# A change to a kernel

A Trainium2 kernel in raw Bass. Each change is traced through the code before it is run; then its result is given, and at the end why.

## The inputs

From the reference program:

~~~python
D_MODEL = 2048
BATCH = 1
SEQ = 256
DEPTH = 1
RET_HEADS = 4
RET_HEAD_DIM = 256
RET_WIDTH = RET_HEADS * RET_HEAD_DIM
RET_CHUNK = 128
RET_ROPE_THETA = 10000.0
MOBA_HEADS = 8
MOBA_HEAD_DIM = 128
MOBA_WIDTH = MOBA_HEADS * MOBA_HEAD_DIM
MOBA_BLOCK = 256
MOBA_TOPK = 3
MOBA_Q_CHUNK = 64
ROPE_THETA = 500000.0
ROT_DIM = MOBA_HEAD_DIM // 4
D_FF = 5632
CONV_WIDTH = 3
EPS = 1e-6
IN_SIZES = (RET_WIDTH, RET_WIDTH, RET_WIDTH, RET_WIDTH,
            MOBA_WIDTH, MOBA_WIDTH, MOBA_WIDTH,
            D_MODEL, D_MODEL)
IN_TOTAL = sum(IN_SIZES)
BRANCH_WIDTH = 1024
N_BRANCH = 3
A_HEADS = 8
A_KV_HEADS = 2
A_HEAD_DIM = 128
A_WIDTH = A_HEADS * A_HEAD_DIM
IDX_HEADS = 16
IDX_DIM = 64
TOPK_MAX = 256
IDX_SCALE = (IDX_DIM ** -0.5) * (IDX_HEADS ** -0.5)
A_SCALE = A_HEAD_DIM ** -0.5
B_HEADS = 8
B_Q_RANK = 512
B_KV_RANK = 256
B_NOPE = 128
B_ROPE = 64
B_QK_DIM = B_NOPE + B_ROPE
B_V = 128
B_WIDTH = B_HEADS * B_V
B_SCALE = B_QK_DIM ** -0.5
ROPE_THETA_2 = 10000.0
def setup_inputs(seed=0):
    out = dict(first_inputs(seed))
    for name, value in second_inputs(seed + 1).items():
        if name != "x":
            out[name + "_2"] = value
    return out
def setup_inputs(seed=0):
    import zlib
    import numpy as np
    out = dict(_drawn_inputs(seed))
    spreads = {}
    factors = {'ret_norm_w': 3.061,
     'conv_b': 6.304,
     'norm_g_2': 5.932,
     'mem_norm_g_2': 8.0,
     'a_q_norm_g_2': 8.0,
     'a_k_norm_g_2': 8.0,
     'b_q_lat_norm_g_2': 8.0,
     'b_kv_lat_norm_g_2': 8.0,
     'b_q_norm_g_2': 8.0,
     'b_k_norm_g_2': 8.0,
     'c_q_norm_g_2': 8.0,
     'c_k_norm_g_2': 8.0}
    for name, (base, spread) in spreads.items():
        noise = np.random.default_rng([zlib.crc32(name.encode()), seed]).standard_normal(out[name].shape)
        drawn = base * np.exp(spread * noise) if base else spread * noise
        out[name] = __import__('jax').numpy.asarray(drawn.astype(out[name].dtype))
    for name, factor in factors.items():
        out[name] = (out[name] * factor).astype(out[name].dtype)
    return out
~~~

## The kernel

This version passes the check below. Parts that the changes do not touch are left out, as marked.

~~~python
from contextlib import ExitStack
import concourse.bass as bass
import numpy as np
from concourse import mybir
F32 = mybir.dt.float32
F32R = mybir.dt.float32r
I32 = mybir.dt.int32
ALU = mybir.AluOpType
ACT = mybir.ActivationFunctionType
AX_X = mybir.AxisListType.X
ds = bass.ds
P = 128
D = 2048
S = 256
T = S // P
FF = 5632
CH = 512
GK = 2
KT = D // P
RING = 4
# ... lines 21 to 25 left out
NCH = D // CH
GD = KT // GK
GW = W // P // GK
# ... lines 29 to 31 left out
CAUS = 3 * P
# ... lines 33 to 43 left out
GROUP0, PROD0 = {}, {}
_g = _n = 0
for _name, _groups, _prods in PHASES:
    GROUP0[_name], PROD0[_name] = _g, _n
    _g, _n = _g + _groups, _n + _prods
GROUPS = _g
MOBA0, RET0, C0, A0, B0, HEADS = 0, 8, 12, 16, 24, 28
PAR = {}
def _columns(table, *widths):
    at = 0
# ... lines 54 to 62 left out
def make_constants():
# ... lines 64 to 72 left out
    for h in range(4):
        lg = np.log1p(-np.exp2(-5.0 - h))
        own = np.where(tri, np.exp(lg * np.maximum(i[:, None] - i[None, :], 0)), 0)
# ... lines 76 to 95 left out
    put("lo", np.tile(low, 4)[:, None])
    put("hi", np.tile(high, 4)[:, None])
# ... lines 98 to 101 left out
class At:
    def __init__(self, base, i=0, per=0):
        self.base, self.i, self.per = base, i, per
    def count(self, k=0):
        return self.base + k + self.i * self.per if self.per else self.base + k
    def slot(self, k):
        return (self.base + k) % RING
    def turn(self, k):
        n = (self.base + k) // RING
        return n + self.i * (self.per // RING) if self.per else n
class Chain:
    def __init__(self, wait, sem):
        self.wait, self.sem, self.total, self.k, self.i, self.per = wait, sem, 0, 0, 0, 0
    def link(self, ins):
        self.k += 1
        ins.then_inc(self.sem, 1)
        self.wait(self.sem, self.total + self.k + self.i * self.per if self.per else self.total + self.k)
# ... lines 119 to 123 left out
    def leave(self, n):
        assert self.k == self.per, (self.k, self.per)
        self.total, self.k, self.i, self.per = self.total + n * self.per, 0, 0, 0
def build(nc, x_in, mem_in, w_stream, params, final_w, pos_pack, constants, out):
    with ExitStack() as ctx:
        def sem(name):
            return ctx.enter_context(nc.semaphore(name))
        START = DMA_SCRATCH + P
        cursor = [START]
        def take(nbytes):
            at = cursor[0]
            cursor[0] += nbytes
            return at
        def sb(name, shape, dt, at):
            return nc.alloc_sbuf_tensor_at(name, shape, dt, offset=at)
        KB = 1024
        at_x, at_ht, at_pa, at_pb, at_u2 = take(16 * KB), take(32 * KB), take(36 * KB), take(16 * KB), take(16 * KB)
        at_u0, at_u1 = take(16 * KB), take(16 * KB)
        X = sb("X", [P, T, D], F32, at_x)
        HT = sb("HT", [P, KT, 2, S], F32R, at_ht)
        PA = sb("PA", [P, T, 4096], F32, at_pa)
        PAC = sb("PAC", [P, 8, T, CH], F32, at_pa)
        PB = sb("PB", [P, T, D], F32, at_pb)
# ... lines 147 to 152 stand in the diff
        MERGED = {"merged1": sb("MERGED1", [P, T, D], F32, at_pb), "merged2": sb("MERGED2", [P, T, D], F32, at_pa + 20 * KB)}
        at_sgx = take(16 * KB)
        SGX = sb("SGX", [P, NCH * T * CH], F32, at_sgx)
        QB = sb("QB", [P, T, 1536], F32, at_pa)
        KVB = sb("KVB", [P, T, 2048], F32, at_u0)
        U = [sb("U0", [P, 8, 2, S], F32R, at_u0), sb("U1", [P, 8, 2, S], F32R, at_u1),
             sb("U2", [P, 8, 2, S], F32R, at_u2)]
        ACTT = sb("ACTT", [P, FT, 2, S], F32R, at_u0)
        FINALW = sb("FINALW", [P, D], F32, at_u0 + 8 * KB)
        FU = sb("FU", [P, FT, S + 2], F32, at_u1)
        FY = sb("FY", [P, FT, S], F32, at_u1 + 4160)
        FA = sb("FA", [P, FT, S], F32, at_pa + 16 * KB)
        FP = sb("FP", [P, FT, S], F32, at_pa + 20 * KB)
        DECAY = sb("DECAY", [P, 4, CAUS], F32, at_u2 + 8 * KB)
# ... lines 167 to 171 left out
        LATT = sb("LATT", [P, 6, 2, S], F32R, at_sgx + 4 * KB)
        SG = {"merge_moba": sb("SG_MOBA", [P, T, CH], F32, at_u2), "merge_c": sb("SG_C", [P, T, CH], F32, at_u2 + 12 * KB),
# ... lines 174 to 181 left out
        SC = sb("SC", [P, 512], F32, at_x + 8 * KB)
        PR = sb("PR", [P, 512], F32, at_x + 10 * KB)
        PT = sb("PT", [P, 512], F32, at_x + 12 * KB)
        OF = sb("OF", [P, T, 256], F32, at_x + 14 * KB)
# ... lines 186 to 202 left out
        RAW = sb("RAW", [P, RING, GK, CH], F32, take(16 * KB))
        WH = sb("WH", [P, RING, GK, CH], F32R, take(16 * KB))
        WL = sb("WL", [P, RING, GK, CH], F32R, take(16 * KB))
# ... lines 206 to 221 left out
        PS = ctx.enter_context(nc.psum_tensor("PS", [P, 8, 512], F32))
# ... lines 223 to 227 left out
        def par(name, k=0, n=1):
            o = k + PAR[name][0]
            return PARAM[:, ds(o, n)]
# ... lines 231 to 235 left out
        IK, IW, KV_LAT, KPE = slice(0, 64), 64, slice(80, 336), slice(336, 400)
        PB_KV, PB_Z, PB_KPE = slice(512, 768), 768, slice(768 + W, 768 + W + 64)
        def rows(dram):
            return dram.rearrange("(t p) d -> p t d", p=P)
        raw_landed = [sem(f"raw_landed{s}") for s in range(RING)]
        hi_split = sem("hi_split")
        lo_split = sem("lo_split")
        group_used = sem("group_used")
        prod_free = sem("prod_free")
# ... lines 245 to 248 left out
        ffn_silu = sem("ffn_silu")
        ffn_prod = sem("ffn_prod")
        ffn_hi = sem("ffn_hi")
        ffn_lo = sem("ffn_lo")
        x_first = [sem(f"x_first{c}") for c in range(NCH)]
# ... lines 254 to 259 stand in the diff
        mem_lo = sem("mem_lo")
        ident_made = sem("ident_made")
        norm_consts = sem("norm_consts")
        x_begun = sem("x_begun")
        half_split = sem("half_split")
        tables_loaded = sem("tables_loaded")
# ... lines 266 to 276 left out
        tr_lo = sem("tr_lo")
# ... lines 278 to 342 left out
        TR = {"h1": 0, "merged1": 16, "h2": 32, "h3": 48, "lat": 64, "merged2": 70}
        BIAS_AT = (3, 5, 8, 11, 13, 15)
        SPLIT_FIRST = (1, 1, 2, 3, 4, 6, 8, 11)
        def pairs_ahead(q):
            return [k for k in range(2 * q + 2 if q else 0, 2 * q + 4) if k < KT]
        PAIRS = 8
        TWOS = PAIRS // 2
        TOPK_AT = 4 * TWOS + 2
# ... lines 351 to 356 stand in the diff
        last_tiles = [12, 13, 14, 15]
        @block.sync
        def _(sp):
            stream = w_stream.rearrange("g p (k n) -> g p k n", k=GK)
            def load(g, g_index, slot):
                sp.dma_start(RAW[:, slot], stream[g_index].rearrange("g p k n -> (g p) k n")).then_inc(raw_landed[slot], 16)
            half = CH // 2
            sp.dma_start(X[:, :, 0:half], rows(x_in)[:, :, 0:half]).then_inc(x_begun, 16)
            sp.dma_start(X[:, :, half:CH], rows(x_in)[:, :, half:CH]).then_inc(x_first[0], 16)
            for g in range(1, RING):
                load(g, ds(g, 1), g)
# ... lines 368 to 377 stand in the diff
        @block.gpsimd
        def _(pool):
            def hold(sem, value):
                pool.wait_ge(sem, value)
                pool.sem_inc(pool_held, 1)
            ch = Chain(hold, pool_chain)
            link = ch.link
            def rstd(n, ready, done_sem, value, ms=MS):
                hold(ready, value)
                link(pool.tensor_tensor(ms[:, 0:n], ms[:, 0:n], con("eps")[:, 0:n], ALU.add))
                ins = pool.tensor_tensor(ms[:, 0:n], ms[:, 0:n], con("half")[:, 0:n], ALU.pow)
                if done_sem is None:
# ... lines 390 to 392 left out
            def rotate(x1, x2, cos, sin, t1, t2, last_sem):
# ... lines 394 to 397 left out
                link(pool.tensor_tensor(x1, x1, t1, ALU.subtract))
                pool.tensor_tensor(x2, x2, t2, ALU.add).then_inc(last_sem, 1)
# ... lines 400 to 450 left out
            hold(head_out, RET0 + 4 + 1)
            hold(pos_loaded, 32)
            with pool.Fori(0, NCH) as i:
                for seg in range(3):
                    hold(dist_used, At(seg + 1, i, 3).count())
                    q = POSB[:, ds(i * 8 + (32 if seg else 0), 8)].unsqueeze(2).broadcast_to([P, 8, P])
                    k = POSB[:, 64 + (P if seg == 2 else 0):64 + (P if seg == 2 else 0) + P].unsqueeze(1).broadcast_to([P, 8, P])
                    pool.tensor_tensor(DI[:], q, k, ALU.subtract).then_inc(dist_ready, 1)
            def low_splits(name, first, end):
                g = At(GROUP0[name])
                for j in range(first + RING, end + RING):
                    hold(hi_split, g.count(j + 1))
                    hold(lo_split, g.count(j))
                    s = g.slot(j)
                    pool.tensor_tensor(WL[:, s], RAW[:, s], WH[:, s].bitcast(F32), ALU.subtract).then_inc(lo_split, 1)
            low_splits("up_ret", GW, POOL_SPLITS)
            rstd(2, norm_ms, norm_rstd, 2, XR[:, 2:4])
            rstd(2, norm_ms, norm_rstd, 3)
# ... lines 469 to 474 stand in the diff
                ch.enter(h, 3)
                hold(qk_tr, At(C0, h, 1).count(1))
                link(pool.tensor_copy(QK[:, 0], PB[:, :, ds(h * 256, 256)]))
                pool.tensor_copy(QK[:, 1], CKV[:, :, ds(h * 256, 256)]).then_inc(qk_raw, 1)
                rstd(4, qk_ms, None, At(0, h, 1).count(1))
# ... lines 480 to 482 left out
            hold(prod_free, 2 + PROD0["b_proj"])
            hold(head_out, C0 + 4 + 1)
            link(pool.tensor_copy(QK[:, 1, :, 0:64], PAC[:, 7, :, IK]))
            pool.tensor_copy(QK[:, 1, :, 64:P], PAC[:, 7, :, IK]).then_inc(idx_fixed, 1)
            with pool.Fori(0, 2) as i:
                for p in range(2):
                    hold(idx_tr, At(1 + p, i, 2).count())
                    src = PAC[:, ds(i + 5, 1), :, 2 * p * P:2 * (p + 1) * P].rearrange("p a t d -> p (a t) d")
                    pool.tensor_copy(QK[:, 0], src).then_inc(idx_fixed, 1)
            def inverse_roots(ms):
                eps, half = [con(n)[:, 0:ms.shape[1] * ms.shape[2]].rearrange("p (t h) -> p t h", t=ms.shape[1])
                             for n in ("eps", "half")]
                link(pool.tensor_tensor(ms, ms, eps, ALU.add))
# ... lines 496 to 540 left out
        def _(pe):
            def group(g, j, body):
                pe.wait_ge(lo_split, g.count(j + 1))
                body(g.slot(j)).then_inc(group_used, 1)
            def rows_product(g, n, j, q, nq, left, cols=CH):
                pair = 2 * (n % 2)
                def body(slot):
                    for kk in range(GK):
                        k = q * GK + kk
                        for t in range(T):
                            hi, lo = left[:, k, 0, t * P:(t + 1) * P], left[:, k, 1, t * P:(t + 1) * P]
                            o = PS[:, pair + t, 0:cols]
                            pe.matmul(o, hi, WH[:, slot, kk, 0:cols], start=k == 0, stop=False)
                            pe.matmul(o, hi, WL[:, slot, kk, 0:cols], start=False, stop=False)
                            ins = pe.matmul(o, lo, WH[:, slot, kk, 0:cols], start=False, stop=k == nq * GK - 1)
                    return ins
                group(g, j, body)
            def product(g, n, j, nq, left, steps=None, before=None, cols=CH):
                pe.wait_ge(prod_free, n.count(1))
# ... lines 560 to 572 left out
            def product_loop(name, iters, parts, steps=None, first=0):
                with pe.Fori(first, iters) as i:
                    products(name, parts, i, steps)
# ... lines 576 to 578 left out
            def transposes(name, src, ks):
                for k in ks:
                    at = TR[name] + k
                    if at >= 4:
                        pe.wait_ge(tr_lo, at - 3)
# ... lines 584 to 586 left out
            def as_it_arrives(name, src):
                def before(q):
# ... lines 589 to 592 left out
                    pe.wait_ge(tr_lo, TR[name] + 2 * q + 2)
# ... lines 594 to 603 left out
            def head_scores(br, H):
                pe.wait_ge(qkt_ready, H.count(1))
                last = len(br["d"]) - 1
                if br is RET:
# ... lines 608 to 612 left out
                    pe.sem_inc(pt_done, 1)
# ... lines 614 to 666 left out
            def first_group():
# ... lines 668 to 685 left out
                ins.then_inc(group_used, 1)
# ... lines 687 to 696 left out
            def moba_step(i, p):
                for r in range(2):
                    H = At(MOBA0 + r, i, 2)
                    if p - 8 * r == 3:
                        pe.wait_ge(qk_tr, H.count(2))
                        pe.sem_inc(qkt_ready, 1)
# ... lines 703 to 708 left out
            def ret_step(i, p):
                H = At(RET0, i, 1)
                st = head_steps(RET, H, lambda s: PA[:, s, ds(i * 256 + 2 * W, 256)], (None, 6, None, 7, None))
                if p == 6:
                    pe.wait_ge(head_out, H.count(1))
                    pe.wait_ge(qk_tr, H.count(2))
                    pe.sem_inc(qkt_ready, 1)
# ... lines 716 to 731 left out
            def out_steps(name, chunks):
                def before(p):
                    if p < GD:
                        pe.wait_ge(tr_lo, TR[name] + 2 * p + 2)
# ... lines 736 to 741 left out
            pe.sem_inc(tr_done, FT * TURNED)
# ... lines 743 to 749 left out
            def ffn_up(g, u, j, before=None):
                bank = 0 if u.base % 2 else 2
                for q in range(GD):
                    if before:
                        before(q)
                    def body(slot):
                        for kk in range(GK):
                            k = q * GK + kk
                            for t in range(T):
                                hi, lo = HT[:, k, 0, t * P:(t + 1) * P], HT[:, k, 1, t * P:(t + 1) * P]
                                o = PS[:, bank + t, :]
                                pe.matmul(o, hi, WH[:, slot, kk, :], start=k == 0, stop=False)
                                pe.matmul(o, hi, WL[:, slot, kk, :], start=False, stop=False)
                                ins = pe.matmul(o, lo, WH[:, slot, kk, :], start=False, stop=k == KT - 1)
                        return ins
                    group(g, j + q, body)
            def ffn_down(g, j, blk, banks, free):
                for c in range(NCH):
                    free(c)
                    for q in range(2):
                        if c == 0:
                            pe.wait_ge(ffn_lo, blk.count(q + 1))
                        def body(slot):
                            for kk in range(GK):
                                k = q * GK + kk
                                for t in range(T):
                                    hi, lo = ACTT[:, k, 0, t * P:(t + 1) * P], ACTT[:, k, 1, t * P:(t + 1) * P]
                                    o = PS[:, banks[c] + t, :]
                                    pe.matmul(o, hi, WH[:, slot, kk, :], start=k == 0, stop=False)
                                    pe.matmul(o, hi, WL[:, slot, kk, :], start=False, stop=False)
                                    ins = pe.matmul(o, lo, WH[:, slot, kk, :], start=False, stop=k == FT - 1)
                            return ins
                        group(g, j + 2 * c + q, body)
            g0 = GROUP0["ffn"]
            def h2_rest(q):
                pe.wait_ge(tr_lo, TR["h2"] + 2 * q + 2)
                if q == GD - 1:
                    pe.sem_inc(tr_done, HALF)
            ffn_up(At(g0), At(0), 0, h2_rest)
            pe.wait_ge(prod_free, 2 + PROD0["mem1"])
# ... lines 790 to 817 left out
            def h3_steps(p):
                if p == 9:
                    pe.wait_ge(norm_rows, 4)
                transposes("h3", ROWS, h3_tiles(p))
            straight("mem2", 2, GD, MEMT, h3_steps)
            def h3_rest(p):
                if p < GD:
                    pe.wait_ge(tr_lo, TR["h3"] + 2 * p + 2)
# ... lines 826 to 832 stand in the diff
                st = head_steps(CMEM, H, lambda s: CKV[:, s, ds(i * 256 + W, 256)],
                                (None, 9, None, 13, None) if turned else (None, 9, 11, 12, 14))
                if p == 9:
                    pe.wait_ge(head_out, H.count(1))
                if p in st:
                    st[p]()
                if p == 9 and turned:
                    pe.sem_inc(pt_done, 1)
            product_loop("a_proj", 3, [(GD, HT)] * 2, c_step)
            for m, cols in ((0, CH), (1, LASTA)):
                product(At(GROUP0["a_proj"] + 6 * GD), At(PROD0["a_proj"] + 6 + m), m * GD, GD, HT,
                        lambda p: c_step(3, p), None, cols)
# ... lines 845 to 876 left out
            pe.wait_ge(tr_lo, TR["lat"] + 6)
# ... lines 878 to 895 left out
            def pair_scores(H):
                pe.wait_ge(qkt_ready, H.count(1))
                pe.wait_ge(head_out, H.count(1))
                cols = (slice(0, P), slice(P, CAUS))
# ... lines 900 to 948 left out
            pe.sem_inc(tr_done, FT * TURNED)
# ... lines 950 to 952 left out
            pe.wait_ge(prod_free, n.count(1))
            for q in range(GD - 1):
                rows_product(g, n.base, (NCH - 1) * GD + q, q, GD, HT)
            def last_body(slot):
                for t in range(T):
                    for kk in range(GK):
                        k = (GD - 1) * GK + kk
                        hi, lo = HT[:, k, 0, t * P:(t + 1) * P], HT[:, k, 1, t * P:(t + 1) * P]
# ... lines 961 to 969 left out
        def _(act):
            ch = Chain(act.wait_ge, act_chain)
            link = ch.link
            def split(g, j):
                act.wait_ge(raw_landed[g.slot(j)], g.turn(j) * 16 + 16)
# ... lines 975 to 981 left out
            def evacuations(name, g, i, p, per_iter, dst, func=ACT.Copy, inv=None):
                if p % GD == GD - 1:
                    c = p // GD
                    n = At(PROD0[name] + c, i, per_iter)
                    act.wait_ge(group_used, g.count(p + 1))
                    pair = 2 * (n.base % 2)
                    o = dst(i * (per_iter * CH) + c * CH if n.per else c * CH)
                    if inv is not None:
                        scaled_by_x(o, pair, func, inv).then_inc(prod_free, 1)
                    else:
                        act.activation(o, PS[:, pair:pair + 2, :], func).then_inc(prod_free, 1)
# ... lines 993 to 1017 left out
            def transposed(name, dst, ks, gain):
                for k in ks:
                    at = TR[name] + k
# ... lines 1021 to 1162 left out
            def bias_step(i, p):
# ... lines 1164 to 1169 left out
                act.activation(BE[:].rearrange("p (b q) s -> p b (q s)", b=2), PS[0:64, 4:6, :], ACT.Copy).then_inc(bias_copied, 1)
# ... lines 1171 to 1175 left out
            def merged_hi(chunks, c):
                act.wait_ge(merged_turned, chunks + c + 1)
                ks = slice(FT * c, FT * c + FT)
                act.activation(HT[:, ks, 0, :], MT[:, ks], ACT.Copy).then_inc(tr_hi, FT)
            for p in range(NCH * GW):
# ... lines 1181 to 1183 left out
                if p % GW == 1:
                    cols = slice(p // GW * CH, (p // GW + 1) * CH)
                    act.dma_start(X[:, :, cols], rows(x_in)[:, :, cols]).then_inc(x_loaded, 16)
# ... lines 1187 to 1191 left out
            def chunk_squares(c):
                act.wait_ge(prod_free, 2 + PROD0["out1"] + c + 1)
# ... lines 1194 to 1199 left out
            for p in range(NCH * GD):
# ... lines 1201 to 1207 left out
                if 22 <= p < 30:
                    act.wait_ge(mem_turned, 16)
                    for k in (2 * p - 44, 2 * p - 43):
                        act.activation(MEMT[:, k, 0, :], MEMX[:, k], ACT.Copy,
                                       scale=par("mem", k)).then_inc(mem_hi, 1)
# ... lines 1213 to 1224 left out
            def taps(u, feature, blk):
# ... lines 1226 to 1228 left out
                for f in range(FT):
                    act.activation(FY[:, f, :], FU[:, f, 2:S + 2], ACT.Identity, scale=par("conv", feature * 4 + (4 * f + 2)),
                                   bias=par("conv", feature * 4 + (4 * f + 3))).then_inc(ffn_tap, 1)
# ... lines 1232 to 1234 left out
            def block_hi(half, n):
                act.wait_ge(ffn_prod, half.count(n + 1))
                act.activation(ACTT[:, 2 * n:2 * n + 2, 0, :], FP[:, 2 * n:2 * n + 2], ACT.Copy).then_inc(ffn_hi, 1)
# ... lines 1238 to 1249 left out
            def block(b):
                g = At(g0 + 2 * GD, b, 3 * GD)
                for p in range(3 * GD):
# ... lines 1253 to 1255 left out
                    if p in (9, 11):
                        act.wait_ge(group_used, g.count())
# ... lines 1258 to 1265 left out
            for p in range(GD):
# ... lines 1267 to 1270 left out
                if p in (4, 6):
                    act.wait_ge(group_used, g.count())
# ... lines 1273 to 1276 left out
            for p in range(2 * GD):
# ... lines 1278 to 1290 left out
                if p >= 8 and p % 2 == 0:
                    cols = slice((p // 2 - 4) * CH, (p // 2 - 3) * CH)
                    act.dma_start(rows(x_scratch)[:, :, cols], X[:, :, cols]).then_inc(x_stored, 16)
                transposed("h3", HT, h3_tiles(p), "norm2")
                if p == 2 * GD - 1:
                    turned_hi(2, (8, 9), "norm2")
                evacuations("mem2", g, 0, p, 2, lambda c: CKV[:, :, 2 * CH + c:3 * CH + c], ACT.Copy, XR[:, 2:4])
# ... lines 1298 to 1307 stand in the diff
                    act.dma_start((BIASL if part else BIAS)[r:r + 32].rearrange("p h (s k) -> p h s k", s=3),
                                  bias_scratch[h:h + 8].rearrange("h s p k -> p h s k")).then_inc(bias_loaded, 16)
            act.wait_ge(prod_free, 2 + PROD0["a_proj"])
            act.activation(PB[:, :, W:2 * W], PB[:, :, W:2 * W], ACT.Silu).then_inc(gate_ready, 1)
            def c_step(i, p):
                if p == 0:
# ... lines 1314 to 1320 left out
            def c_block(i):
                g = At(GROUP0["a_proj"], i, 2 * GD)
                for p in range(2 * GD):
                    split(g, p + RING)
                    if p % GD == GD - 1:
                        c = p // GD
                        dst = PAC[:, ds(i * 2 + c, 1)].rearrange("p a t n -> p (a t) n")
                        evacuate(At(PROD0["a_proj"] + c, i, 2), g.count(p + 1), dst)
# ... lines 1329 to 1337 left out
            def index_step(p):
                m = p // 4
                if p % 4 == 1 and m < TWOS:
# ... lines 1341 to 1343 left out
                    act.activation(QKT[:, 0], PS[:, 4, :].rearrange("p (c s) -> p c s", c=2), ACT.Copy).then_inc(idx_ready, 1)
# ... lines 1345 to 1360 left out
            act.wait_ge(prod_free, 2 + PROD0["b_proj"])
            for p in range(3 * GD):
                g = At(GROUP0["b_proj"])
                split(g, p + RING)
                if p == 9:
                    act.wait_ge(prod_free, 2 + PROD0["b_proj"] + 1)
# ... lines 1367 to 1371 left out
            act.sem_inc(a_ms, 1)
# ... lines 1373 to 1378 left out
            def latent_steps(p):
                if p == 2:
                    act.activation(PB[:, :, PB_Z:PB_Z + W], PB[:, :, PB_Z:PB_Z + W], ACT.Silu).then_inc(gate_ready, 1)
# ... lines 1382 to 1394 left out
            def square_q(c):
                act.wait_ge(prod_free, 2 + n0 + c + 1)
                cols = slice(c * CH, (c + 1) * CH)
                return act.activation(SQQ[:, :, cols], QB[:, :, cols], ACT.Square, scale=scale)
            def square_k(c):
                act.wait_ge(prod_free, 2 + n0 + 3 + c + 1)
                src = KVB[:, :, c * CH:(c + 1) * CH].rearrange("p t (h d) -> p t h d", h=2)[:, :, :, 0:P]
                return act.activation(SQK[:, :, 2 * c:2 * c + 2, :], src, ACT.Square, scale=scale)
            for p in range(10):
                split(At(g0), p + RING)
                if p == 0:
                    act.wait_ge(head_out, A0 + 8 + 1)
                    act.wait_ge(prod_free, 2 + n0)
# ... lines 1408 to 1419 left out
            def b_step(i, p):
                H = At(B0, i, 1)
                if p == 2 and not isinstance(i, int):
                    act.wait_ge(qk_tr, H.count(2))
                    act.activation(BQT[:, 0:2, :], BQT[:, 0:2, :], ACT.Copy, scale=par("bqn"))
                    act.activation(BQT[:, 2:4, :], BQT[:, 2:4, :], ACT.Copy, scale=par("bkn")).then_inc(qkt_ready, 1)
                elif p == 2:
# ... lines 1427 to 1429 left out
                    act.activation(BQT[:, 4:6, :], PS[:, 6, :].rearrange("p (a s) -> p a s", a=2), ACT.Copy).then_inc(qkt_ready, 1)
# ... lines 1431 to 1437 left out
                elif p == 7:
                    act.wait_ge(pt_done, H.count(1))
                    act.activation(BPT[:], PS[:, 4:6, 0:CAUS], ACT.Copy).then_inc(pt_ready, 1)
                elif p == 10:
                    act.wait_ge(ot_done, H.count(1))
                    act.activation(U[2][:, ds(i * 2, 2), 0, :], PS[:, 7, :].rearrange("p (r s) -> p r s", r=2),
                                   ACT.Copy).then_inc(ot_hi, 1)
# ... lines 1445 to 1469 left out
        def _(dve):
# ... lines 1471 to 1493 left out
            def transposed(name, dst, ks, gain):
                for k in ks:
                    at = TR[name] + k
                    dve.wait_ge(tr_hi, at + 1)
                    hi, ps = dst[:, k, 0, :].bitcast(F32), PS[:, 4 + at % 4, 0:S]
# ... lines 1499 to 1589 left out
            def head_output(br, H, h):
# ... lines 1591 to 1593 left out
                for c in range(nd):
                    u = U[br["u"]]
                    hi, lo = u[:, ds(h * nd + c, 1), 0, :].bitcast(F32), u[:, ds(h * nd + c, 1), 1, :]
# ... lines 1597 to 1614 left out
            for b in range(4):
                own = slice(32 * b, 32 * b + 32)
# ... lines 1617 to 1680 left out
            def merge(name, iters, chunks, merged, links=0, steps=None, apart=False, first=None):
                add = name == "merge_a"
# ... lines 1683 to 1732 left out
                link(dve.tensor_scalar(hot, DI[:], con("lo"), None, ALU.is_ge))
                dve.scalar_tensor_tensor(out=hot, in0=DI[:], scalar=con("hi"), in1=hot.bitcast(F32), op0=ALU.is_lt,
                                         op1=ALU.mult).then_inc(onehot, 1)
# ... lines 1736 to 1743 left out
            def up_chunk(name, merged, chunks, c, between=None):
                n, end = PROD0[name] + c, GROUP0[name] + (c + 1) * GW
                cols = slice(c * CH, (c + 1) * CH)
# ... lines 1747 to 1763 left out
            def merged_lo(name, c):
                ks = slice(FT * c, FT * c + FT)
                dve.wait_ge(tr_hi, TR[name] + FT * c + FT)
                dve.tensor_tensor(HT[:, ks, 1, :], MT[:, ks], HT[:, ks, 0, :].bitcast(F32), ALU.subtract).then_inc(tr_lo, FT)
# ... lines 1768 to 1776 left out
            dve.wait_ge(prod_free, 2 + PROD0["up_ret"])
            merged_chunks("up_ret", "merged1", 0)
            dve.wait_ge(lo_split, GROUP0["up_ret"] + POOL_SPLITS + RING)
            def residual(name, p):
                c = p // GD
                n = PROD0[name] + c
                dve.wait_ge(group_used, GROUP0[name] + p + 1)
# ... lines 1784 to 1791 left out
            for p in range(POOL_SPLITS - NCH * GW, NCH * GD):
# ... lines 1793 to 1797 left out
                if 22 <= p < 30:
                    for k in (2 * p - 44, 2 * p - 43):
                        dve.wait_ge(mem_hi, k + 1)
                        dve.scalar_tensor_tensor(out=MEMT[:, k, 1, :], in0=MEMX[:, k], scalar=par("mem", k),
                                                 in1=MEMT[:, k, 0, :].bitcast(F32), op0=ALU.mult, op1=ALU.subtract).then_inc(mem_lo, 1)
                if p % GD == GD - 1:
                    residual("out1", p).then_inc(prod_free, 1)
            for p in range(GD):
                if p < DVE_MEM0:
                    split(At(GROUP0["mem0"]), p + RING)
                if p == 1:
                    dve.wait_ge(x_sq, 1)
                    dve.tensor_reduce(MS[:, 0:T], MSC[:], AX_X, ALU.add).then_inc(norm_ms, 1)
# ... lines 1811 to 1817 left out
            dve.wait_ge(lo_split, GROUP0["mem0"] + GD + RING)
            def up_turn(u, end, parts):
                dve.wait_ge(group_used, end)
# ... lines 1821 to 1828 left out
            def conv(f, tile, feature):
# ... lines 1830 to 1833 left out
                dve.scalar_tensor_tensor(out=y, in0=z[:, 0:S], scalar=par("conv", feature * 4 + 4 * f), in1=y,
                                         op0=ALU.mult, op1=ALU.add).then_inc(ffn_conv, 1)
# ... lines 1836 to 1842 left out
            def block_lo(half, n):
                dve.wait_ge(ffn_hi, half.count(n + 1))
                dve.tensor_tensor(ACTT[:, 2 * n:2 * n + 2, 1, :], FP[:, 2 * n:2 * n + 2], ACTT[:, 2 * n:2 * n + 2, 0, :].bitcast(F32),
                                  ALU.subtract).then_inc(ffn_lo, 1)
            def down_add(c, bank, end):
                dve.wait_ge(group_used, end)
                o = X[:, :, c * CH:(c + 1) * CH]
                dve.tensor_tensor(o, PS[:, bank:bank + 2, :], o, ALU.add).then_inc(down_added, 1)
# ... lines 1851 to 1897 left out
            dve.sem_inc(x_done, 1)
            dve.wait_ge(fw_loaded, 16)
            for p in range(2 * GD):
# ... lines 1901 to 1903 left out
                    scaled_rows(X, X, p - 1, FINALW[:]).then_inc(x_done, 1)
                if p == 6:
                    dve.wait_ge(norm_rstd, 5)
                    for t in range(T):
                        scaled_rows(ROWS, X, t, inv=MST[:, 0, 0]).then_inc(norm_rows, 1)
# ... lines 1909 to 1918 stand in the diff
                    dve.tensor_tensor(BIAS[:, half], BIAS[:, half], BIASL[:, half], ALU.add)
            dve.wait_ge(gate_ready, 2)
            def mem_turn(H, a):
                dve.wait_ge(qk_fixed, H.count(1))
                src = QK[32 * a:32 * a + 32].rearrange("p z t d -> p (z t d)").rearrange("p (n s) -> p n s", s=P)
                dst = QKR.rearrange("p z t c s -> p (z t c) s")
# ... lines 1925 to 1928 left out
            def c_block(i):
                turned = rows_turned(CMEM, i)
                st = head_steps(CMEM, At(C0, i, 1), At(8, i, 1), i, lambda t: PB[:, t, ds(i * 256 + W, 256)],
# ... lines 1932 to 1948 left out
            masked, left = SC, OF[:].rearrange("p t d -> p (t d)")
# ... lines 1950 to 1962 left out
            dve.wait_ge(prod_free, 2 + PROD0["b_proj"])
            for p in range(3 * GD):
                split(At(GROUP0["b_proj"]), p + RING)
                if p % 4 < 2 and 4 <= p < TOPK_AT:
# ... lines 1967 to 1975 left out
                    if c:
                        dve.sem_inc(idx_sum, 1)
                if p == TOPK_AT - 2:
# ... lines 1979 to 1982 left out
                    dve.tensor_copy(PB[:, :, PB_KPE], PAC[:, 7, :, KPE]).then_inc(lat_rows, 1)
                if p >= TOPK_AT:
                    topk_round(p - TOPK_AT)
            for p in range(GD):
# ... lines 1987 to 1995 left out
                if p in (5, 6):
                    half = BIAS[:, (p - 5) * 4:(p - 4) * 4]
                    dve.tensor_tensor(half, half, SC[:, 0:CAUS].unsqueeze(1).broadcast_to([P, REL_HEADS // 2, CAUS]),
                                      ALU.add).then_inc(sel_ready, 1)
# ... lines 2000 to 2015 left out
            for p in range(10):
                split(At(GROUP0["b_up"]), p + RING)
                if p == 6:
                    dve.wait_ge(bq_sq, 1)
                    dve.tensor_reduce(MST[:, 0].rearrange("p t h -> p (t h)"), SQQ[:].rearrange("p t (h d) -> p (t h) d", d=192),
                                      AX_X, ALU.add).then_inc(bq_ms, 1)
            dve.wait_ge(bk_sq, 1)
            dve.tensor_reduce(MST[:, 1].rearrange("p t h -> p (t h)"), SQK[:].rearrange("p t h d -> p (t h) d"),
                              AX_X, ALU.add).then_inc(bk_ms, 1)
# ... lines 2025 to 2036 left out
            def b_step(i, p):
                H = At(B0, i, 1)
                own, ahead = not (isinstance(i, int) and i == 0), not (isinstance(i, int) and i == NCH - 1)
# ... lines 2040 to 2090 left out
def lay_out(x):
    w_in, w_in2 = x["w_in"][0], x["w_in_2"][0]
    stream = np.empty((GROUPS, P, GK * CH), np.float32)
    at = [0]
# ... lines 2095 to 2136 left out
    def par(name, value):
        o, n = PAR[name]
        pack[:, o:o + n] = value
# ... lines 2140 to 2183 left out
~~~

## The check

Each version is built for the chip and then run in the instruction-level simulator with its race detector on. The run must end, and the outputs must be finite and agree with the reference within bounds. A version can fail by a data race, a semaphore race, a deadlock, NaN or inf, wrong values, a read of memory that it has not written, or a refusal by the build. The simulator fills memory that was never written with NaN and refuses most reads of bytes that still belong to an earlier tile.

## Change 1, to the kernel above

~~~diff
--- before.py
+++ after.py
@@ -147,6 +147,14 @@
         ROWS = sb("ROWS", [P, T, D], F32, at_pa)
         MEMR = sb("MEMR", [P, T, D], F32, at_pa + 16 * KB)
         HROWS = sb("HROWS", [P, KT // 2, S], F32, at_pa + 24 * KB)
+        HBLK = HROWS[:].rearrange("p (q e) (t s) -> p q e t s", e=2, t=T)
+        TX = [sb(f"TX{n}", [P, 3, CH], F32, at) for n, at in enumerate((at_pa, at_pa + 24 * KB))]
+        SUMH = sb("SUMH", [P, 4, 4, P], F32R, at_pa + 8 * KB)
+        SUML = sb("SUML", [P, 4, 4, P], F32R, at_pa + 16 * KB)
+        SUMR = sb("SUMR", [P, 4, 4, P], F32, at_u0)
+        TXH = sb("TXH", [P, 2, 3, CH], F32R, at_x)
+        TXL = sb("TXL", [P, 2, 3, CH], F32R, at_u0)
+        ZU = [sb(f"ZU{n}", [P, CH], F32, at) for n, at in enumerate((at_x + 12 * KB, at_x + 14 * KB, at_pa + 32 * KB, at_pa + 34 * KB))]
         MEMT = sb("MEMT", [P, KT, 2, S], F32R, at_pb)
         MEMX = sb("MEMX", [P, KT, S], F32, at_pa)
         MQKV = sb("MQKV", [P, T, 3 * W], F32, at_pb)
@@ -254,6 +262,18 @@
         x_loaded = sem("x_loaded")
         mem_turned = sem("mem_turned")
         rows_half = sem("rows_half")
+        rows_scaled = sem("rows_scaled")
+        sums_made = sem("sums_made")
+        sums_hi = sem("sums_hi")
+        sums_lo = sem("sums_lo")
+        t1_made = sem("t1_made")
+        t2_made = sem("t2_made")
+        tx_made = sem("tx_made")
+        tx_hi = sem("tx_hi")
+        tx_lo = sem("tx_lo")
+        tx_used = sem("tx_used")
+        z_copied = sem("z_copied")
+        combined = sem("combined")
         merged_turned = sem("merged_turned")
         merged_gated = sem("merged_gated")
         mem_hi = sem("mem_hi")
@@ -351,6 +371,15 @@
         HALF = KT // 2
         def h3_tiles(p):
             return range(2 * p - 18, 2 * p - 16) if 9 <= p < 13 else ()
+        M1, M2, M3, M4, M5, M6, M7, C22 = range(8)
+        own = 2 * (PROD0["c_proj"] % 2)
+        other = 2 - own
+        BANK = {M1: 4, M2: 5, M5: 6, M3: 7, M6: own, M7: own + 1, M4: other, C22: other + 1}
+        HALFWAY = 2 * GD
+        PAIR_Q = (4, 0, 5, 1, 6, 2, 7, 3)
+        def seven_of(j):
+            i = (j - HALFWAY) // 2
+            return i // 2 if 0 <= i < GD and i % 2 == 0 else None
         TURNED = NCH - 1
         DVE_MEM0 = 3
         POOL_SPLITS = NCH * GW + 1
@@ -368,10 +397,21 @@
                 for c in ((), (1,), (), (2, 3))[g]:
                     cols = slice(c * CH, (c + 1) * CH)
                     sp.dma_start(X[:, :, cols], rows(x_in)[:, :, cols]).then_inc(x_first[c], 16)
-            with sp.Fori(1, GROUPS // RING) as r:
-                for s in range(RING):
-                    sp.wait_ge(lo_split, r * RING + (s + 1 - RING))
-                    load(None, ds(r * RING + s, 1), s)
+            paired = GROUP0["c_proj"] + HALFWAY
+            assert paired % RING == 0
+            def rounds(first, last):
+                with sp.Fori(first // RING, last // RING) as r:
+                    for s in range(RING):
+                        sp.wait_ge(lo_split, r * RING + (s + 1 - RING))
+                        load(None, ds(r * RING + s, 1), s)
+            rounds(RING, paired)
+            for j in range(2 * GD):
+                s = seven_of(HALFWAY + j - RING)
+                if s is not None:
+                    sp.wait_ge(tx_made, s + 1)
+                sp.wait_ge(lo_split, paired + j + 1 - RING)
+                load(None, ds(paired + j % 2 * GD + PAIR_Q[j // 2], 1), j % RING)
+            rounds(paired + 2 * GD, GROUPS // RING * RING)
             for g in range(GROUPS // RING * RING, GROUPS):
                 sp.wait_ge(lo_split, g + 1 - RING)
                 load(g, ds(g, 1), g % RING)
@@ -469,6 +509,26 @@
             low_splits("mem0", DVE_MEM0, GD)
             rstd(2, norm_ms, norm_rstd, 4)
             rstd(2, norm_ms, norm_rstd, 5, MST[:, 0, 0])
+            hold(rows_scaled, 1)
+            a11, a12, a21, a22 = [HBLK[:, :, e, t, :] for t in range(T) for e in range(2)]
+            s1, s2, s3, s4 = [SUMR[:, n] for n in range(4)]
+            link(pool.tensor_tensor(s1, a21, a22, ALU.add))
+            link(pool.tensor_tensor(s2, s1, a11, ALU.subtract))
+            link(pool.tensor_tensor(s3, a11, a21, ALU.subtract))
+            pool.tensor_tensor(s4, a12, s2, ALU.subtract).then_inc(sums_made, 1)
+            hold(sums_made, 1)
+            for s in range(GD // 2):
+                g, j = At(GROUP0["c_proj"]), HALFWAY + 4 * s
+                a, b = g.slot(j), g.slot(j + 1)
+                hold(raw_landed[a], g.turn(j) * 16 + 16)
+                hold(raw_landed[b], g.turn(j + 1) * 16 + 16)
+                if s >= 2:
+                    hold(tx_lo, s - 1)
+                b11, b12, b22 = RAW[:, a, 0], RAW[:, b, 0], RAW[:, b, 1]
+                link(pool.tensor_tensor(TX[s % 2][:, 2], b22, b12, ALU.subtract))
+                pool.tensor_tensor(b12, b12, b11, ALU.subtract).then_inc(t1_made, 1)
+                hold(t1_made, s + 1)
+                pool.tensor_tensor(TX[s % 2][:, 0], b22, b12, ALU.subtract).then_inc(t2_made, 1)
             hold(x_stored, 16 * NCH)
             hold(prod_free, 2 + PROD0["a_proj"])
             with pool.Fori(0, 4) as h:
@@ -826,7 +886,58 @@
                 if p == GD - 1:
                     pe.sem_inc(tr_done, HALF)
             products("c_proj", [(GD, HT)] * 2, 0, None, h3_rest)
-            product_loop("c_proj", 2, [(GD, HT)] * 2, first=1)
+            gc, nc0 = At(GROUP0["c_proj"]), PROD0["c_proj"]
+            def block_products(o, left, wide, start, stop):
+                (hi, lo), (bh, bl) = left, wide
+                pe.matmul(o, hi, bh, start=start, stop=False)
+                pe.matmul(o, hi, bl, start=False, stop=False)
+                return pe.matmul(o, lo, bh, start=False, stop=stop)
+            def tile(k, t):
+                cols = slice(t * P, (t + 1) * P)
+                return HT[:, k, 0, cols], HT[:, k, 1, cols]
+            def eight(q, j, first, last):
+                for c, outs in enumerate(((M2, M4), (M3, C22))):
+                    def body(slot):
+                        for kk in range(GK):
+                            for t in range(T):
+                                ins = block_products(PS[:, BANK[outs[t]], :], tile(q * GK + kk, t), (WH[:, slot, kk], WL[:, slot, kk]),
+                                                     first and outs[t] == C22 and kk == 0, last and kk == GK - 1)
+                        return ins
+                    group(gc, j + c, body)
+            def seven(q, j, s, first, last):
+                a, b = gc.slot(j), gc.slot(j + 1)
+                def sums(n):
+                    return SUMH[:, n, q - 4, :], SUML[:, n, q - 4, :]
+                def wide(slot, kk):
+                    return WH[:, slot, kk], WL[:, slot, kk]
+                def extra(n):
+                    return TXH[:, s % 2, n], TXL[:, s % 2, n]
+                k = GK * q
+                parts = {M1: (tile(k, 0), wide(a, 0)), M2: (tile(k + 1, 0), wide(a, 1)), M3: (sums(3), wide(b, 1)),
+                         M4: (tile(k + 1, 1), extra(1)), M5: (sums(0), wide(b, 0)), M6: (sums(1), extra(0)), M7: (sums(2), extra(2))}
+                for m in (M1, M2, M5, M3, M6, M7, M4):
+                    if m == M1:
+                        pe.wait_ge(lo_split, gc.count(j + 1))
+                    if m == M5:
+                        pe.wait_ge(lo_split, gc.count(j + 2))
+                    if m == M6:
+                        pe.wait_ge(tx_lo, s + 1)
+                        if first:
+                            pe.wait_ge(prod_free, nc0 + 3)
+                    if m == M4 and first:
+                        pe.wait_ge(prod_free, nc0 + 4)
+                    ins = block_products(PS[:, BANK[m], :], *parts[m], first, last and m in (M1, M5, M6, M7))
+                    if m in (M2, M3):
+                        ins.then_inc(group_used, 1)
+                    if m == M4:
+                        ins.then_inc(tx_used, 1)
+            pe.wait_ge(sums_lo, 1)
+            for i, q in enumerate(PAIR_Q):
+                j = HALFWAY + 2 * i
+                if i % 2 == 0:
+                    seven(q, j, i // 2, i == 0, i == GD - 2)
+                else:
+                    eight(q, j, i == 1, i == GD - 1)
             def c_step(i, p):
                 H = At(C0, i, 1)
                 turned = rows_turned(CMEM, i)
@@ -1298,10 +1409,25 @@
             act.wait_ge(x_stored, 16 * NCH)
             for p in range(4 * GD):
                 g = At(GROUP0["c_proj"])
+                s = seven_of(p + RING) if p % 2 else None
+                if s is not None:
+                    act.wait_ge(t1_made, s + 1)
                 split(g, p + RING)
                 if p < 3:
                     turned_hi(2, (10 + 2 * p, 11 + 2 * p), "norm2")
-                evacuations("c_proj", g, 0, p, 4, lambda c: PB[:, :, c:c + CH])
+                if p == 9:
+                    act.wait_ge(sums_made, 1)
+                    act.activation(SUMH[:], SUMR[:], ACT.Copy).then_inc(sums_hi, 1)
+                if s is not None:
+                    act.wait_ge(tx_made, s + 1)
+                    if s >= 2:
+                        act.wait_ge(tx_used, s - 1)
+                    act.activation(TXH[:, s % 2], TX[s % 2][:], ACT.Copy).then_inc(tx_hi, 1)
+                if p < HALFWAY:
+                    evacuations("c_proj", g, 0, p, 4, lambda c: PB[:, :, c:c + CH])
+                if p == 4 * GD - 3:
+                    act.wait_ge(tx_used, GD // 2)
+                    act.activation(ZU[0][:], PS[:, BANK[M1], :], ACT.Copy).then_inc(z_copied, 1)
                 if p % 2 and p < 4 * RING:
                     part, r = p // 8, 32 * (p // 2 % 4)
                     h = 32 * part + 8 * (p // 2 % 4)
@@ -1909,10 +2035,54 @@
                 transposed("h3", HT, h3_tiles(p), "norm2")
                 if 8 <= p:
                     rows_turn_half(4, ((), (0, 1), (2, 3), (4, 5), (6, 7), (8, 9, 10), (11, 12, 13), (14, 15))[p - 8])
+            z, u2, u3, u4 = [part[:] for part in ZU]
+            def add(o, m, x):
+                return dve.tensor_tensor(o, PS[:, BANK[m], :], x, ALU.add)
+            def c_out(t, c):
+                return PB[:, t, (2 + c) * CH:(3 + c) * CH]
             for p in range(4 * GD):
                 if p < 4:
                     turned_lo("h3", (8 + 2 * p, 9 + 2 * p), "norm2")
+                    for k in (8 + 2 * p, 9 + 2 * p):
+                        o = HROWS[:, k - HALF]
+                        dve.wait_ge(tr_lo, TR["h3"] + k + 1)
+                        ins = dve.tensor_scalar(o, o, par("norm2", k), None, ALU.mult)
+                    if p == 3:
+                        ins.then_inc(rows_scaled, 1)
                 split(At(GROUP0["c_proj"]), p + RING)
+                s = seven_of(p + RING) if p % 2 else None
+                if p == 10:
+                    dve.wait_ge(sums_hi, 1)
+                    dve.tensor_tensor(SUML[:], SUMR[:], SUMH[:].bitcast(F32), ALU.subtract).then_inc(sums_lo, 1)
+                if s is not None:
+                    dve.wait_ge(t2_made, s + 1)
+                    a = At(GROUP0["c_proj"]).slot(p + RING - 1)
+                    dve.tensor_tensor(TX[s % 2][:, 1], RAW[:, a, 1], TX[s % 2][:, 0], ALU.subtract).then_inc(tx_made, 1)
+                if p % 2 == 0 and p and seven_of(p + RING - 2) is not None:
+                    s = seven_of(p + RING - 2)
+                    dve.wait_ge(tx_hi, s + 1)
+                    dve.wait_ge(sums_lo, 1)
+                    dve.tensor_tensor(TXL[:, s % 2], TX[s % 2][:], TXH[:, s % 2].bitcast(F32), ALU.subtract).then_inc(tx_lo, 1)
+                if p == 4 * GD - 3:
+                    dve.wait_ge(z_copied, 1)
+                    add(u2, M6, z).then_inc(combined, 1)
+                    dve.wait_ge(combined, 1)
+                    add(u3, M7, u2)
+                    add(u4, M5, u2).then_inc(combined, 1)
+                    dve.wait_ge(combined, 2)
+                    dve.sem_inc(prod_free, 1)
+                    add(u2, M5, u3).then_inc(combined, 1)
+                if p == 4 * GD - 2:
+                    dve.wait_ge(group_used, GROUP0["c_proj"] + p + 1)
+                    add(c_out(0, 0), M2, z)
+                    add(c_out(1, 0), M4, u3)
+                if p == 4 * GD - 1:
+                    dve.wait_ge(group_used, GROUP0["c_proj"] + p + 1)
+                    dve.wait_ge(combined, 3)
+                    add(c_out(0, 1), M3, u4)
+                    add(c_out(1, 1), C22, u2).then_inc(combined, 1)
+                    dve.wait_ge(combined, 4)
+                    dve.sem_inc(prod_free, 1)
                 if p in (26, 28):
                     dve.wait_ge(bias_loaded, 128)
                     half = slice((p - 26) * 2, (p - 26) * 2 + 4)
~~~

### Trace

1. Hunks in order.
 - Buffers: HBLK is a view of HROWS. TX0/TX1, SUMH/SUML and ZU2/ZU3 lie in the PA area, SUMR/TXL at `at_u0`, TXH and ZU0/ZU1 at `at_x`.
 - Twelve new semaphores.
 - A BANK map for M1..M7 and C22, `HALFWAY` = 16, `PAIR_Q`, `seven_of`.
 - SP: the load loop is cut into `rounds`, a 16-group paired loop, and `rounds` again.
 - Pool: sums s1..s4, and t1, t2, t3 for four pairs.
 - PE: `seven`/`eight` replace the last two c_proj chunks.
 - ACT: waits t1_made, makes SUMH and TXH, copies ZU0.
 - DVE: scales HROWS, makes SUML, TX[1], TXL, combines, and does two of the `prod_free` increments.

2. Algebra. For a pair, slot a holds b11 and b21, slot b holds b12 and b22. Pool makes t3 = b22-b12 in TX[2], t1 = b12-b11 in place in RAW[b,0], and t2 = b22-t1 in TX[0]. DVE makes b21-t2 in TX[1]. With s1..s4 from a11..a22, u2 = M1+M6, u3 = u2+M7 and u4 = u2+M5. The outputs are M1+M2, u4+M3, u3+M4 (M4 carries the reversed sign) and u3+M5+C22. `eight` adds the plain products into M2, M4, M3 and C22. The values close.

3. Starts and stops. The first `seven` starts seven banks; C22 starts at `i == 1`, kk 0. M1, M5, M6 and M7 stop at i=6, the rest at i=7, kk=1. Each accumulates in its own bank, so no start clears another group's bits: the Trainium skill's PSUM page gives the cleared region as one 2 KiB bank.

4. Do the banks arrive free? M6 waits `prod_free` nc0+3 (chunk 0 copied out of `own`) and M4 waits nc0+4 (chunk 1 out of `other`). Banks 4 to 7 last held h3 transposes, and `h3_rest` reached tr_lo TR+16 before this. The reads at the end follow tx_used 4 through z_copied, then group_used +31 and +32. While ACT reads bank 4, PE writes other banks. The first a_proj product needs nc0+5, which is given after u2 and u3 have read both `own` banks.

5. `prod_free` has two incrementers, ACT then DVE. DVE's two follow z_copied, issued after both ACT evacuations. ACT waits `2 + PROD0["a_proj"]` = nc0+6 before its a_proj evacuations. That orders them.

6. Trip numbers. `seven_of` gives s=0 for j=16,17; s=1 for 20,21; s=2 for 24,25; s=3 for 28,29. ACT and DVE meet these at odd p = 13, 17, 21, 25, and TXL at p = 14, 18, 22, 26. At p=13 ACT waits t1_made 1, splits 17, then waits tx_made 1. DVE splits 17, waits t2_made 1, and increments tx_made. No cycle appears. PE's first M6 needs tx_lo 1 from p=14 and nc0+3, both reachable. At p=29 tx_used 4 needs only work through pair i=6, whose tx_lo 4 comes at p=26.

7. Overlays. TX1 covers HROWS, but Pool writes it at s=1, after s1..s4 have read HROWS and the hold on sums_made. DVE scales each HROWS tile only after `tr_lo` for it. TXL covers SUMR: DVE waits sums_lo first. TXH over X follows ACT's x_stored wait. TX double buffering: Pool at s>=2 holds tx_lo s-1, so s=2 waits for TXL of s=0. TXH reuse waits tx_used s-1. These close.

8. RAW has readers beyond the splits: Pool reads RAW[a,0], RAW[b,0], RAW[b,1], and DVE reads RAW[a,1] for TX[1]. What keeps SP from reloading a slot before them? In the paired loop `s = seven_of(HALFWAY + j - RING)` names the slot's earlier occupant. j=4,5 map to 16,17 and wait tx_made 1; j=8,9 wait 2; j=12,13 map to 24,25 and wait 3. j stops at 15, whose occupant is 27. So tx_made 4 is never waited for by SP.

9. Who then reloads the slots of 28 and 29? `rounds(paired + 2 * GD, ...)`, whose first trip has r*RING = paired+16, which is relative group 32, the next phase. Its slots 0 and 1 are those of 28 and 29. Its only wait is `sp.wait_ge(lo_split, r * RING + (s + 1 - RING))`: for s=0, paired+13, relative 29, met when group 28's low split is done.

10. Could lo_split 29 imply the extra readers are finished? DVE does `split(..., 28)` at p=24. TX[1] for s=3 is at p=25, after `split(..., 29)` and `dve.wait_ge(t2_made, 4)`, so that read of RAW[a,1] comes after the increment SP waits for. Pool's `b12 - b11` for s=3 holds raw_landed of both slots and tx_lo 2; group 28's split does not wait t1_made 4, since that wait stands before ACT's split of 29 (p=25). Nothing orders the DMA of group 32 after either read of slot a.

11. Slot b likewise: group 33's load waits relative lo_split 30. This implies t1_made 4 through hi_split, but not t2_made 4, so Pool's `b22 - b12` read for t2 is unordered with that load. The DMA writes the same bytes of RAW, SBUF, with no semaphore between. Ring turnover does not help, as SP itself waits on nothing else.

12. Weighing: the algebra, banks, overlays and waits traced above close. The missing tx_made 4 wait across the boundary into the second `rounds` leaves a write of RAW unordered with DVE and Pool reads on every schedule. If the DMA arrived early, t4 and t1 would also be wrong, but the race detector should report the unordered access first. The forecast is a data race on RAW at the end of c_proj.

Verdict before the run: it fails with a data race (chance of passing: 5 in 100).

### Result

The version failed with a data race.

~~~text
RaceCondition: Single-core race (core 0)
WRITE(RAW_120) without proper synchronization with prior op READ(RAW_120) which is Pool instruction #189, but this WRITE is only synchronized with Pool instructions through #187. The current op is SDMA packets on HWDGE queue of SP (qSPDynamicHW) engines 0,1,2,3,4,5,6,7,8,9,10,11,12,13,14,15 (#572 on engine 0).
Prior Instruction I-790 :  PL TensorTensor out=[dt.float32@RAW_120_set+1024:[[4096, 128], [1, 512]]] in=[dt.float32@RAW_120_set+1024:[[4096, 128], [1, 512]], dt.float32@RAW_120_set:[[4096, 128], [1, 512]]] op=AluOpType.subtract  update:S[t1_made]++1
Current Instruction I-248 :  SP DMACopy out=[dt.float32@RAW_120_set:[[4096, 128], [1, 1024]], R64[SP_bcreg0_lo:SP_bcreg0_hi]] in=[dt.float32@w_stream_set:R[SP_tmp_246][[1024, 128], [1, 1024]], R64[SP_bcreg0_lo:SP_bcreg0_hi]] queue=qSPDynamicHW mode=Copy oob_is_err=True cce_op=AluOpType.bypass single_packet=False ant_dge_precooked=True  update:S[raw_landed0]+=16
~~~

## Trying a fix

Steps 8 to 10 found it. Pool #189 (I-790, `update:S[t1_made]`) reads slot 0 as b11; I-248, its address from `SP_tmp_246`, is the slot 0 load in the second `rounds`. Pool is ordered only through #187, because SP never waits for `tx_made` 4.

~~~diff
--- before.py
+++ after.py
@@ -412,4 +412,5 @@
                 sp.wait_ge(lo_split, paired + j + 1 - RING)
                 load(None, ds(paired + j % 2 * GD + PAIR_Q[j // 2], 1), j % RING)
+            sp.wait_ge(tx_made, GD // 2)
             rounds(paired + 2 * GD, GROUPS // RING * RING)
             for g in range(GROUPS // RING * RING, GROUPS):
~~~

`GD // 2` is 4. DVE's fourth `tx_made` follows its RAW[a,1] read and `t2_made` 4, hence Pool's reads of both slots. It is reached at p = 25 and needs only groups up to 29, while group 32 is first split at p = 28, so no cycle appears. One wait also covers slot b of step 11. The remaining risk is a second fault in the overlays or left-out lines that this race hid. Chance of passing: 82 in 100.

The patched version passed the check.

The run confirms that waiting for `tx_made` 4 removes the reported race and exposes no second fault; the patched version was not run on a chip. It cures the fault: slots 0 and 1 are reloaded only after Pool's and DVE's last extra reads. What it gives up, the overlap of group 32's load with those reads, was the race itself. No further reload needs the wait, since later loads follow it on SP. The run did not test the slot 1 race of step 11 by itself.

## Why change 1 failed

A reload must be ordered after every reader of the old bytes, and `lo_split` counts only the splits. The rule comes from the code and the message. Before change 1 the printed readers of RAW were those splits, so that wait sufficed. On a chip the Trainium skill's architecture page calls unsynced concurrent access a real hazard; an early load could corrupt t1 and later sums (not run).

The trace in hindsight. The forecast was right. Steps 8 to 10 decided it. A recount agrees with them, with the slots of 28 and 29, and with p = 13, 17, 21, 25 of step 6. Step 12 has one loose name, in "t4 and t1 would also be wrong": the code has no t4; what slot 0 feeds is t1 and TX[1], that is b21 minus t2. Steps 10 and 11 take the split's effect from left-out lines. Step 11's slot 1 race was not reported; the patched version closes it by the same wait. The pass supports the closures in steps 2 to 7 in the simulator.

To carry over. When a ring buffer gains readers beyond the one its reload wait counts, check that every reload of the affected slots is ordered after those readers, by its own wait or by one before it, including the first reload after the special loop ends.
